# A change to a kernel

A Trainium2 kernel in raw Bass. Each change is traced through the code before it is run; then its result is given, and at the end why.

## The inputs

From the reference program:

~~~python
D_MODEL = 1024
BATCH = 1
SEQ = 512
DEPTH = 2
GRID_W = 64
CTX_LEN = 256
N_MIXERS = 2
EPS = 1e-6
NEG_INF = -1e30
GLA_HEADS = 4
GLA_DK = D_MODEL // 2
GLA_DV = D_MODEL
GLA_HK = GLA_DK // GLA_HEADS
GLA_HV = GLA_DV // GLA_HEADS
GLA_GATE_RANK = 16
GLA_GATE_NORM = 16.0
GLA_CHUNK = 64
GLA_IN = 2 * GLA_DK + 2 * GLA_DV + 2 * GLA_GATE_RANK
SWA_HEADS = 16
SWA_KV_HEADS = 2
SWA_HD = 64
SWA_WINDOW = 128
SWA_BLOCK = 128
SWA_Q = SWA_HEADS * SWA_HD
SWA_KV = SWA_KV_HEADS * SWA_HD
SWA_QKV = SWA_Q + 2 * SWA_KV
ROPE_THETA = 10000.0
FFN_HIDDEN = ((8 * D_MODEL + 3 * 256 - 1) // (3 * 256)) * 256
kernel_name = "hybrid_gla_swa_sink_prefix_dit"
f32 = jnp.float32
_drawn_inputs = setup_inputs
def setup_inputs(seed: int = 0) -> dict:
    key = jax.random.key(seed)
    ks = jax.random.split(key, 20)
    n_gla = (DEPTH + 1) // 2
    n_swa = DEPTH // 2
    D = D_MODEL
    def nrm(k, shape, s):
        return jax.random.normal(k, shape, f32) * s
    return {
        "x": nrm(ks[0], (BATCH, SEQ, D), 1.0),
        "c": nrm(ks[1], (BATCH, D), 1.0),
        "ctx": nrm(ks[2], (BATCH, CTX_LEN, D), 1.0),
        "c_ctx": nrm(ks[3], (D,), 1.0),
        "w_ada": nrm(ks[4], (DEPTH, D, 6 * D), 0.5 * D ** -0.5),
        "b_ada": nrm(ks[5], (DEPTH, 6 * D), 0.01),
        "norm_mix": 1.0 + nrm(ks[6], (DEPTH, D), 0.02),
        "norm_ffn": 1.0 + nrm(ks[7], (DEPTH, D), 0.02),
        "gla_w_in": nrm(ks[8], (n_gla, D, GLA_IN), D ** -0.5),
        "gla_w_gate_up": nrm(ks[9], (n_gla, 2, GLA_GATE_RANK, GLA_DK), GLA_GATE_RANK ** -0.5),
        "gla_b_gate_up": nrm(ks[10], (n_gla, 2, GLA_DK), 0.1),
        "gla_w_o": nrm(ks[11], (n_gla, GLA_DV, D), GLA_DV ** -0.5),
        "gla_o_norm": 1.0 + nrm(ks[12], (n_gla, GLA_HV), 0.02),
        "swa_w_qkv": nrm(ks[13], (n_swa, D, SWA_QKV), D ** -0.5),
        "swa_b_qkv": nrm(ks[14], (n_swa, SWA_QKV), 0.01),
        "swa_w_o": nrm(ks[15], (n_swa, SWA_Q, D), SWA_Q ** -0.5),
        "swa_sinks": nrm(ks[16], (n_swa, SWA_HEADS), 0.5),
        "ffn_w_in": nrm(ks[17], (DEPTH, D, 2 * FFN_HIDDEN), D ** -0.5),
        "ffn_w_out": nrm(ks[18], (DEPTH, FFN_HIDDEN, D), FFN_HIDDEN ** -0.5),
        "norm_final": 1.0 + nrm(ks[19], (D,), 0.02),
    }
def setup_inputs(seed=0):
    import zlib
    import numpy as np
    out = dict(_drawn_inputs(seed))
    spreads = {}
    factors = {'b_ada': 3.748,
     'norm_mix': 6.835,
     'norm_ffn': 6.624,
     'gla_b_gate_up': 6.378,
     'gla_o_norm': 8.0,
     'swa_b_qkv': 37.402,
     'swa_sinks': 8.0,
     'norm_final': 8.071}
    for name, (base, spread) in spreads.items():
        noise = np.random.default_rng([zlib.crc32(name.encode()), seed]).standard_normal(out[name].shape)
        drawn = base * np.exp(spread * noise) if base else spread * noise
        out[name] = __import__('jax').numpy.asarray(drawn.astype(out[name].dtype))
    for name, factor in factors.items():
        out[name] = (out[name] * factor).astype(out[name].dtype)
    return out
~~~

## The kernel

This version passes the check below. Parts that the changes do not touch are left out, as marked.

~~~python
import concourse.bass as bass
import numpy as np
from concourse import mybir
from concourse.alu_op_type import AluOpType as ALU
F32 = mybir.dt.float32
F32R = mybir.dt.float32r
BF16 = mybir.dt.bfloat16
I32 = mybir.dt.int32
U8 = mybir.dt.uint8
ACT = mybir.ActivationFunctionType
AX = mybir.AxisListType
P = 128
D = 1024
DC = D // P
LX, LC = 512, 256
T = LC + LX
# ... lines 17 to 22 left out
GH, GK, GV = 4, 128, 256
# ... lines 24 to 29 left out
NEG = -1e30
QK0, V0, R0, GO0, F0 = 0, 4, 8, 12, 16
FFN_SLABS = FC + 4 * len(PARTS)
KV0 = F0 + FFN_SLABS
Q0 = KV0 + 1
# ... lines 35 to 40 stand in the diff
          gla_w_o, gla_o_norm, swa_w_qkv, swa_b_qkv, swa_w_o, swa_sinks, ffn_w_in, ffn_w_out, norm_final,
          rope_cos, rope_sin, out):
    base = (nc.sbuf_base + 31) // 32 * 32
    nc.alloc_sbuf_tensor("arena", [P, (nc.sbuf_usable_end - base - 64) // 4], F32)
    base = (base + 31) // 32 * 32
    def at(name, offset, shape, dt=F32):
        size = int(np.prod(shape[1:])) * {F32: 4, F32R: 4, I32: 4, BF16: 2, U8: 1}[dt]
        assert base + offset + size <= nc.sbuf_usable_end, name
        return nc.alloc_sbuf_tensor_at(name, shape, dt, offset=base + offset)
    ROW = T * 4
# ... lines 51 to 58 left out
    W = H + 2 * DC * ROW
    SLAB = DC * 256 * 4
# ... lines 61 to 63 left out
    ADA = W + 4 * SLAB
    ada_w = at("ada_w", ADA, [P, DC, 256])
    A = ADA + SLAB
# ... lines 67 to 71 left out
    ada_pre = [at(f"ada_pre{j}", A + j * SLAB, [P, DC, 256]) for j in range(6)]
# ... lines 73 to 75 left out
    y_out = at("y_out", A, [P, 4, D])
    TM = A + 2 * DC * ROW
    tmp = [at(f"tmp{j}", TM + j * ROW, [P, T]) for j in range(4)]
    sq = [at(f"sq{j}", TM + (4 + j) * ROW, [P, T]) for j in range(2)]
    ssq = at("ssq", TM + 6 * ROW, [P, T])
# ... lines 81 to 86 stand in the diff
    ki_f = at("ki_f", TM + 5 * ROW, [P, T])
    kend = at("kend", TM + 6 * ROW, [P, 2, TILES, P])
    r_act = at("r_act", TM + 8 * ROW, [P, 2, T])
    S = at("S", TM + 10 * ROW, [P, 2, 2, GV])
    A_f = at("A_f", TM + 10 * ROW + 4096, [P, 3, P])
# ... lines 92 to 96 left out
    g_whi = at("g_whi", TM + 4096, [P, DC, P], F32R)
    y_rot = at("y_rot", TM, [P, T])
    y_sw = at("y_sw", TM + ROW, [P, LX])
    pr = [at(f"pr{j}", TM + ROW + 2048 + j * 2592, [P, 648]) for j in range(3)]
    pT = at("pT", TM + 12928, [P, 2, 5, 512])
# ... lines 102 to 123 stand in the diff
    eps_t = small("eps_t", [P, 1])
    dec = small("dec", [P, 2, NCH])
    row_max = small("row_max", [P, 4])
    neg_max = small("neg_max", [P, 4])
    den = small("den", [P, 4])
    rden = small("rden", [P, 4])
    sinks = small("sinks", [1, SH])
    ps = nc.alloc_psum_tensor("ps", [P, 8 * 512], F32)
    def bank(b, lo=0, n=512):
        return ps[:, b * 512 + lo:b * 512 + lo + n]
    S67 = bank(6, 256, T)
    def sem(name):
        return nc.alloc_semaphore(name)
    in_vec, in_x, in_ada, in_gw, in_cos = sem("in_vec"), sem("in_x"), [sem(f"in_ada{j}") for j in range(8)], sem("in_gw"), sem("in_cos")
    in_w = [sem("in_w0"), sem("in_w1")]
# ... lines 139 to 145 stand in the diff
    amul_ok, t_ok, hh_ok, h_ok = sem("amul_ok"), sem("t_ok"), sem("hh_ok"), sem("h_ok")
    sg_ok, ah_ok, a_ok = sem("sg_ok"), sem("ah_ok"), sem("a_ok")
    gw_ok, gwh_ok, gwl_ok, gl_done, gl_ok = sem("gw_ok"), sem("gwh_ok"), sem("gwl_ok"), sem("gl_done"), sem("gl_ok")
    z_done, za_ok, ze_ok, zl_ok, zm_ok, ls_ok, cs_ok = (sem(s) for s in ("z_done", "za_ok", "ze_ok", "zl_ok", "zm_ok", "ls_ok", "cs_ok"))
    e1_ok, e2_ok, e3_ok, d3_ok, qd_ok, ke_ok, ki_ok = (sem(s) for s in ("e1_ok", "e2_ok", "e3_ok", "d3_ok", "qd_ok", "ke_ok", "ki_ok"))
    kt_done, kk_ok, a_done, am_ok, as_ok = (sem(s) for s in ("kt_done", "kk_ok", "a_done", "am_ok", "as_ok"))
    kv_done, s_ok, inter_done, core_done = (sem(s) for s in ("kv_done", "s_ok", "inter_done", "core_done"))
    osq_ok, f1_ok, f2_ok, goh_ok, go_ok = (sem(s) for s in ("osq_ok", "f1_ok", "f2_ok", "goh_ok", "go_ok"))
    y_ok, sw_ok, yc_ok, yr_ok, qh_ok, ql_ok, vb_ok, vt_done, vt_ok = (sem(s) for s in (
        "y_ok", "sw_ok", "yc_ok", "yr_ok", "qh_ok", "ql_ok", "vb_ok", "vt_done", "vt_ok"))
    sink_ok, sc_done, mx_ok, nm_ok, ex_ok, rd_ok, pn_ok = (sem(s) for s in ("sink_ok", "sc_done", "mx_ok", "nm_ok", "ex_ok", "rd_ok", "pn_ok"))
    ta_done, tb_done, pa_ok, pb_ok, pv_done, soh_ok, so_ok = (sem(s) for s in (
        "ta_done", "tb_done", "pa_ok", "pb_ok", "pv_done", "soh_ok", "so_ok"))
    yf_ok, yt_done, yo_ok = sem("yf_ok"), sem("yt_done"), sem("yo_ok")
# ... lines 160 to 168 stand in the diff
    def v3(ap, n):
        return ap.rearrange("p (m o) -> p m o", o=1).to_broadcast([ap.shape[0], ap.shape[1], n])
    def seg(b0, chunk, s):
# ... lines 172 to 178 stand in the diff
    block = block_cm.__enter__()
    @block.sync
    def _(sp):
        def load_slab(n, i, pieces, kc=8):
            if n >= 2:
                sp.wait_ge(slab_done, n - 1 + 2 * i)
            for dst, src in pieces(n % 2):
                sp.dma_start(dst, src).then_inc(in_w[n % 2], 16)
        def cols(w, c0, kc=8, r0=0):
# ... lines 188 to 193 left out
        def gate_up(w, f):
            def pieces(s):
                for a in range(2):
                    yield (w_raw[s][:, :, a * P:(a + 1) * P],
# ... lines 198 to 204 stand in the diff
        with nc.allow_non_contiguous_dma(reason="small vectors"):
            sp.dma_start(vec_a[:, :], b_ada.rearrange("l (e p) -> (l e) p", p=P)).then_inc(in_vec, 16)
            r = 0
            for src in (norm_mix.rearrange("l (e p) -> (l e) p", p=P), norm_ffn.rearrange("l (e p) -> (l e) p", p=P),
# ... lines 209 to 213 left out
                sp.dma_start(vec_b[r:r + m, :], src).then_inc(in_vec, 16)
                r += m
            sp.dma_start(sinks[:, :], swa_sinks).then_inc(in_vec, 16)
        sp.dma_start(x_in[:, 0:2, :], ctx_in[0].rearrange("(a p) d -> p a d", p=P)).then_inc(in_x, 16)
        sp.dma_start(x_in[:, 2:TILES, :], x[0].rearrange("(a p) d -> p a d", p=P)).then_inc(in_x, 16)
        for j in range(8):
            sp.dma_start(ada_pre[j][:, :, :], w_ada[0][:, j * 256:(j + 1) * 256].rearrange("(k p) n -> p k n", p=P))\
              .then_inc(in_ada[j], 16)
        for n in range(R0 + 4):
            load_slab(n, 0, cols(gla_w_in[0], n * 256))
            load_unit(n)
            if n == 2:
                sp.wait_ge(gw_ok, 1)
                with nc.allow_non_contiguous_dma(reason="16 gate columns"):
                    for g in range(2):
# ... lines 229 to 231 left out
                        sp.dma_start(g_up[32 * g:32 * g + RANK, :], gla_w_gate_up[0, g]).then_inc(in_gw, 16)
# ... lines 233 to 235 left out
        def ffn(l, n0):
            n = n0
            for f0, fc in PARTS:
# ... lines 239 to 244 left out
                with sp.Fori(0, 2) as i:
                    for e in range(2):
                        load_slab(n + e, i, cols(ffn_w_out[l], i * 512 + e * 256, fc, f0 * P))
                        if has_unit(n):
                            load_unit(units_before(n) + e, i * 2)
                n += 4
        ffn(0, F0)
        sp.dma_start(cosT[:, :], rope_cos).then_inc(in_cos, 16)
        sp.dma_start(sinT[:, :], rope_sin).then_inc(in_cos, 16)
# ... lines 254 to 260 stand in the diff
        for t in range(4):
            sp.wait_ge(yo_ok, t + 1)
            sp.dma_start(out[0, t * P:(t + 1) * P, :], y_out[:, t, :]).then_inc(out_done, 16)
        sp.wait_ge(out_done, 64)
    @block.gpsimd
    def _(pool):
        ready = [0]
        def step(ins):
            ready[0] += 1
            ins.then_inc(const_ok, 1)
            pool.wait_ge(const_ok, ready[0])
        step(pool.memset(ones[:, :], 1.0))
# ... lines 273 to 283 stand in the diff
                step(pool.memset(m[a:a + CHUNK, a:a + CHUNK], 1.0))
            step(pool.affine_select(out=m[:, :], in_=m[:, :], compare_op=ALU.is_ge, fill=0.0, base=0,
# ... lines 286 to 296 stand in the diff
            if n in FREE_BEFORE:
                m = FREE_BEFORE[n]
                pe.wait_ge(out_free[m % 2], m // 2 + 1)
            if n >= 2:
                pe.wait_ge(out_free[s], n // 2 + i)
# ... lines 302 to 307 stand in the diff
                for ch in range(2):
                    blk = slice(ch * P, (ch + 1) * P)
                    for j, (w, r) in enumerate(((w_hi, x_hi), (w_hi, x_lo), (w_lo, x_hi))):
                        for sg in segs:
                            last = mm(seg(b0, ch, sg), w[s][:, k, blk], r(sg), start=(k == 0 and j == 0 and
                                      not (sg == CTX and ch == 1)), stop=(k == kc - 1 and j == 2), skip=(sg == CTX))
            last.then_inc(slab_done, 1)
        def h_in(k):
            return (lambda s: h_hi[:, k, s[0]:s[1]]), (lambda s: h_lo[:, k, s[0]:s[1]])
        def a_in(k):
            return (lambda s: a_hi[:, k, s[0]:s[1]]), (lambda s: a_lo[:, k, s[0]:s[1]])
        def go_in(k):
            return (lambda s: go[:, k // 2, 0, k % 2, s[0]:s[1]]), (lambda s: go[:, k // 2, 1, k % 2, s[0]:s[1]])
# ... lines 321 to 332 stand in the diff
                last = mm(bank(6, 8 + t, 1), lane[:, t * P:(t + 1) * P], ones[:, 0:1], True, True)
            last.then_inc(ss_done, 1)
        def spread(m, tiles, diag):
# ... lines 336 to 338 left out
            mm(bank(7), ones[:, :], diag(2, TILES), True, True).then_inc(bc_done, 1)
        pe.wait_ge(const_ok, N_CONST)
        pe.wait_ge(in_vec, 160)
        pe.transpose(bank(7, 0, 96), vec_a[:, :], ident[0:96, 0:96])
        pe.transpose(bank(7, 96, NVEC - 96), vec_b[:, :], ident[0:NVEC - 96, 0:NVEC - 96]).then_inc(vtp_done, 1)
        pe.wait_ge(in_x, 32)
        for ch in range(DC):
            if ch >= 2:
                pe.wait_ge(x_ok, ch - 1)
            for t in range(TILES):
                f = (ch % 2) * 1024 + 256 + t * P
# ... lines 350 to 362 stand in the diff
            stats_no[0] += 1
            statistics(m, tiles)
            spread(m, tiles, lambda a, b: dgl[:, a:b, :])
        def h_wait(l, per):
            return lambda k: pe.wait_ge(h_ok, H_BASE[l] + per * (k + 1))
# ... lines 368 to 377 stand in the diff
                    last = mm(S67[:, sg[0]:sg[1]], w[:, k, :], r[:, k, sg[0]:sg[1]], k == 0 and j == 0,
                              k == DC - 1 and j == 2)
        last.then_inc(gl_done, 1)
        for n in range(V0, V0 + 4):
            s, b0 = n % 2, slab_banks(n)
# ... lines 383 to 396 stand in the diff
                pe.wait_ge(f2_ok, 2 * h) if d == 0 else pe.wait_ge(f1_ok, h)
            if d == 0:
                pe.wait_ge(mod_ok, R0 + 1 + h)
            elif h == 0:
                pe.wait_ge(out_free[1], V0 // 2 + 2)
# ... lines 402 to 406 left out
            last.then_inc(z_done, 1)
        def k_turn(h, d):
            pe.wait_ge(ke_ok, 2 * h + d + 1)
            if d == 0:
                pe.wait_ge(mod_ok, R0 + 2 + h)
# ... lines 412 to 420 left out
        def core(h):
# ... lines 422 to 441 left out
            pe.wait_ge(out_free[h % 2], (R0 + h) // 2 + 1)
# ... lines 443 to 469 left out
        for h in range(GH):
            before = {5: lambda: (gate_pre(h, 0), gate_pre(h, 1))}
# ... lines 472 to 502 stand in the diff
                done += fc
                def ready(k, done=done, fc=fc):
                    if k in (0, fc - 1):
# ... lines 506 to 514 stand in the diff
        ffn(0, F0, BOTH, 2)
        norm(range(TILES))
        slab(KV0, 0, h_in, BOTH, k_wait=h_wait(2, 2))
        for n in range(Q0, Q0 + 4):
            slab(n, 0, h_in, (LAT,))
            if n == Q0:
                pe.wait_ge(vb_ok, 1)
                for t in range(TILES):
# ... lines 523 to 530 stand in the diff
        def scores(i):
            u, hh = i // 4, i % 4
# ... lines 533 to 549 left out
            nk = 256 + hi - lo
            mm(bank(b0 + 1, nk - 512, 1), ones[0:1, :], sinks[0:1, head:head + 1], nk == 512, True, skip=True)\
                .then_inc(sc_done, 1)
        def turn(i):
            u = i // 4
            b = u // 4
            nb = 2 + (keys(b)[1] - keys(b)[0]) // WB
            pe.wait_ge(pn_ok, i + 1)
            for a, b_, done, half in ((0, 3, ta_done, 0), (3, nb, tb_done, 1)):
                bk = 4 + (2 * i + half) % 3
                if half == 0 and i >= 2:
                    pe.wait_ge(pb_ok, i - 1)
# ... lines 562 to 568 stand in the diff
            lo, hi = keys(b)
            tiles = [0, 1] + list(range(lo // P, hi // P))
# ... lines 571 to 574 left out
            for j, t in enumerate(tiles):
                last = mm(ps[64 * par:64 * par + 64, 7 * 512:8 * 512], v_tok[:, t, g * HD:(g + 1) * HD],
                          pT[:, u % 2, j, :], j == 0, j == len(tiles) - 1)
# ... lines 578 to 592 stand in the diff
            if n == SO0:
                pe.wait_ge(ex_ok, NS)
                pe.wait_ge(pa_ok, NS)
                pe.wait_ge(so_ok, 8)
            slab(n, 0, so_in, (LAT,))
# ... lines 598 to 600 left out
        for t in range(4):
# ... lines 602 to 605 left out
            for ch in range(DC):
                last = pe.transpose(ps[:, (t % 2) * 1024 + ch * P:(t % 2) * 1024 + (ch + 1) * P],
                                    y_fin[:, ch, t * P:(t + 1) * P], ident[:, :])
            last.then_inc(yt_done, 1)
    @block.scalar
    def _(act):
        def split(n, i=0, kc=8):
# ... lines 613 to 618 stand in the diff
            if m >= 2:
                act.wait_ge(sum_ok, m - 1)
# ... lines 621 to 625 left out
        def modulate(l, segs, sh):
            for ch in range(DC):
                for s in segs:
                    m = H_BASE[l] + ch * len(segs) + segs.index(s)
                    act.wait_ge(t_ok, m + 1)
                    act.activation(h_hi[:, ch, s[0]:s[1]], tmp[ch % 2][:, s[0]:s[1]], ACT.Identity,
                                   bias=mods[:, sh + ch, int(s == CTX):int(s == CTX) + 1]).then_inc(hh_ok, 1)
        act.wait_ge(const_ok, N_CONST)
# ... lines 634 to 641 stand in the diff
        modulate(0, BOTH, 0)
        for n in range(QK0, QK0 + 4):
# ... lines 644 to 646 left out
            for ch in range(2):
                for s in BOTH:
# ... lines 649 to 660 stand in the diff
            act.wait_ge(z_done, m + 1)
            if d == 0 and h > 0:
                act.wait_ge(go_ok, 2 * h)
# ... lines 664 to 680 left out
        def keys_in(h, d):
# ... lines 682 to 684 left out
            act.activation(kend[:, d, :, :].rearrange("p t n -> p (t n)"), ps[:, b * 512 + 256:b * 512 + 1024], ACT.Copy).then_inc(kk_ok, 1)
        def head_tail(h):
            deviation(1 + h, GV)
            for v in range(2):
                act.wait_ge(f2_ok, 2 * h + v + 1)
                act.activation(go[:, h, 0, v, :], tmp[1 + 2 * v][:, :], ACT.Copy).then_inc(goh_ok, 1)
        for h in range(GH):
# ... lines 692 to 696 left out
            act.wait_ge(slab_done, n + 1)
            for ch in range(2):
# ... lines 699 to 704 stand in the diff
            act.wait_ge(inter_done, 11 * (h + 1))
            for v in range(2):
                last = act.activation(tmp[v][:, :], ps[:, 3 * 512 + v * T:3 * 512 + (v + 1) * T], ACT.Square)
            last.then_inc(osq_ok, 1)
        head_tail(3)
        for n in range(GO0, F0):
# ... lines 711 to 722 stand in the diff
                    last = act.activation(tmp[s][:, sg[0]:sg[1]], seg(3 * s, 0, sg), ACT.Silu)
# ... lines 724 to 729 stand in the diff
                with act.Fori(0, fc // 2 - last_pair) as i:
                    for e in range(2):
                        up(n + e, i, u, i * 2 + e, 8)
                if last_pair:
                    for e in range(2):
                        up(n + fc - 2 + e, 0, u, fc - 2 + e, 8 if e == 0 else PARTS[2][1])
                n += fc
                u += fc
                if part < 2:
# ... lines 739 to 744 stand in the diff
                            split(n + e + 1, 0, fc if e < 3 else 8)
                        for ch in range(2):
                            squares(f"ffn{l}", 2 * e + ch, a)
                n += 4
        ffn(0, F0, BOTH)
# ... lines 750 to 784 left out
        def keys_n(b):
            return 256 + (min(b + 2, NB) - max(b - 1, 0)) * WB
        def part_b(i):
            u, hh = i // 4, i % 4
            nb = keys_n(u // 4) // P
            act.wait_ge(tb_done, i + 1)
            bk = 4 + (2 * i + 1) % 3
            act.activation(pT[:, u % 2, 3:nb, hh * P:(hh + 1) * P],
                           bank(bk, 0, (nb - 3) * P).rearrange("p (a q) -> p a q", q=P), ACT.Copy).then_inc(pb_ok, 1)
        def out_hi(v):
            b, g = v // 2, v % 2
            act.wait_ge(pv_done, 2 * v + 2)
            act.activation(so_hi[:, 4 * g:4 * g + 4, b * WB:(b + 1) * WB],
                           bank(7).rearrange("p (a q) -> p a q", q=P), ACT.Copy).then_inc(soh_ok, 1)
        for i in range(64):
            nk = keys_n(i // 16)
            act.wait_ge(nm_ok, i + 1)
            if i >= 3:
                act.wait_ge(tb_done, i - 2)
            act.activation(pr[i % 3][:, 0:nk + 1], ps[:, (i % 2) * 1024:(i % 2) * 1024 + nk + 1], ACT.Exp,
                           bias=neg_max[:, i % 4:i % 4 + 1], scale=HD ** -0.5, accum_out=den[:, i % 4:i % 4 + 1])\
               .then_inc(ex_ok, 1)
            if i >= 1:
# ... lines 808 to 814 stand in the diff
        out_hi(7)
        for n in range(SO0, F1):
# ... lines 817 to 822 left out
        for t in range(4):
            act.wait_ge(yt_done, t + 1)
            act.activation(y_out[:, t, :], ps[:, (t % 2) * 1024:(t % 2 + 1) * 1024], ACT.Copy).then_inc(yo_ok, 1)
    @block.vector
    def _(dve):
        def split(n, i=0, kc=8):
            s = n % 2
            dve.wait_ge(whi_ok, n + 1 + 2 * i)
            dve.tensor_tensor(w_lo[s][:, 0:kc, :], w_raw[s][:, 0:kc, :], w_hi[s][:, 0:kc, :].bitcast(F32),
                              ALU.subtract).then_inc(wlo_ok, 1)
# ... lines 833 to 843 left out
        def diagonal(m, dst, t0=0):
# ... lines 845 to 848 left out
            dve.tensor_tensor(dst, idb, v3(rstd[:, t0:TILES], P), ALU.mult).then_inc(dg_ok, 1)
        def normalise(l, m, segs, sc, nw, sh):
            dve.scalar_tensor_tensor(amul[:, :, :], mods[:, sc:sc + 8, :], 1.0, v3(vec[:, nw:nw + 8], 2),
                                     ALU.add, ALU.mult).then_inc(amul_ok, 1)
# ... lines 853 to 856 left out
            def scaled(j):
                ch, s = items[j]
                c_ = int(s == CTX)
                if j >= 2 * len(segs):
                    dve.wait_ge(h_ok, H_BASE[l] + j + 1 - 2 * len(segs))
                dve.scalar_tensor_tensor(tmp[ch % 2][:, s[0]:s[1]], xT[:, ch, s[0]:s[1]], amul[:, ch, c_:c_ + 1],
                                         S67[:, s[0]:s[1]], ALU.mult, ALU.mult).then_inc(t_ok, 1)
            scaled(0)
            for j, (ch, s) in enumerate(items):
                if j + 1 < len(items):
                    scaled(j + 1)
                c_ = int(s == CTX)
                dve.wait_ge(hh_ok, H_BASE[l] + j + 1)
# ... lines 870 to 880 stand in the diff
            s = n % 2
            dve.wait_ge(slab_done, n + 1 + 2 * i)
            for ch in range(2):
                for sg in segs:
# ... lines 885 to 888 left out
                if mark and ch == 0:
                    last.then_inc(x_ok, 1)
            if mark:
                last.then_inc(x_ok, 1)
                dve.wait_ge(x_ok, mark(n))
# ... lines 894 to 896 left out
        dve.wait_ge(const_ok, N_CONST)
        dve.wait_ge(vtp_done, 1)
        dve.tensor_copy(vec[:, :], bank(7, 0, NVEC)).then_inc(vec_ok, 1)
# ... lines 900 to 903 left out
        dve.tensor_scalar(sinks[:, :], sinks[:, :], HD ** 0.5, None, ALU.mult).then_inc(sink_ok, 1)
        for ch in range(DC):
            dve.wait_ge(xt_done, ch + 1)
            f = (ch % 2) * 1024 + 256
            dve.tensor_copy(xT[:, ch, :], ps[:, f:f + T]).then_inc(x_ok, 1)
# ... lines 909 to 917 stand in the diff
        split(0)
        normalise(0, 0, BOTH, 8, V_NMIX, 0)
        dve.wait_ge(h_ok, 16)
        dve.memset(g_w[:, :, :], 0.0).then_inc(gw_ok, 1)
        for n in range(QK0, QK0 + 4):
# ... lines 923 to 939 left out
        def decay(h, d):
# ... lines 941 to 950 left out
            dve.tensor_tensor(tmp[2][:, :], tmp[2][:, :], tmp[1][:, :], ALU.subtract).then_inc(ls_ok, 1)
# ... lines 952 to 958 left out
            dve.tensor_tensor(tmp[2][:, :].rearrange("p (n c) -> p n c", c=CHUNK),
                              c3[:, :, e:e + 1].to_broadcast([P, NCH, CHUNK]), c3, ALU.subtract).then_inc(d3_ok, 1)
# ... lines 961 to 964 left out
            dve.tensor_tensor(tmp[2][:, :], k, tmp[0][:, :], ALU.mult).then_inc(ke_ok, 1)
            dve.wait_ge(e2_ok, m + 1)
            dve.tensor_tensor(ki_f[:, :] if d == 0 else k, k, tmp[3][:, :], ALU.mult).then_inc(ki_ok, 1)
# ... lines 968 to 1003 left out
        def head_tail(h):
# ... lines 1005 to 1007 left out
            for v in range(2):
                dve.scalar_tensor_tensor(tmp[1 + 2 * v][:, :], tmp[1 + 2 * v][:, :], vec[:, V_ON + v:V_ON + v + 1],
                                         S67, ALU.mult, ALU.mult).then_inc(f2_ok, 1)
            for v in range(2):
                dve.wait_ge(goh_ok, 2 * h + v + 1)
                dve.tensor_tensor(go[:, h, 1, v, :], tmp[1 + 2 * v][:, :], go[:, h, 0, v, :].bitcast(F32),
                                  ALU.subtract).then_inc(go_ok, 1)
# ... lines 1015 to 1034 left out
        for n in range(GO0, F0):
            split(n + 1)
            plain(n, "gla", 2 * (n - GO0), 16, BOTH, True)
        def ffn(l, m, n0, segs):
            a = segs[0][0]
# ... lines 1040 to 1045 stand in the diff
                    last = dve.tensor_tensor(tmp[2 + s][:, sg[0]:sg[1]], tmp[s][:, sg[0]:sg[1]], seg(3 * s, 1, sg),
                                             ALU.mult)
                last.then_inc(out_free[s], 1)
# ... lines 1049 to 1051 left out
                dve.tensor_tensor(lo, tmp[2 + s][:, a:T], hi.bitcast(F32), ALU.subtract).then_inc(a_ok, 1)
            normalise(2 * l + 1, m, segs, l * 48 + 32, V_NFFN + 8 * l, l * 48 + 24)
            for part, (f0, fc) in enumerate(PARTS):
# ... lines 1055 to 1060 left out
                if last_pair:
                    for e in range(2):
                        up(n + fc - 2 + e, 0, u + fc - 2 + e, fc - 2 + e, 8 if e == 0 else PARTS[2][1])
                n += fc
                u += fc
                if part < 2:
# ... lines 1067 to 1072 stand in the diff
                else:
                    for e in range(4):
                        if n + e + 1 < N_SLABS:
                            split(n + e + 1, 0, fc if e < 3 else 8)
                        plain(n + e, f"ffn{l}", 2 * e, l * 48 + 40, segs, False)
# ... lines 1078 to 1080 left out
        def turn_halves(f, y):
            dve.wait_ge(y_ok, f + 1)
            dve.tensor_tensor(y, y, cosT[:, :], ALU.mult)
            dve.tensor_tensor(y_sw[:, :], y_sw[:, :], sinT[:, :], ALU.mult).then_inc(yc_ok, 1)
# ... lines 1085 to 1097 left out
        for n in range(Q0, Q0 + 4):
            split(n + 1)
            for ch in range(2):
# ... lines 1101 to 1104 left out
                for r in range(2):
                    dve.wait_ge(qh_ok, 2 + 2 * f + r)
                    dve.tensor_tensor(q_st[64 * (1 - r):64 * (1 - r) + 64, 2 * f + r, :],
                                      y_rot[64 * r:64 * r + 64, 0:LX],
                                      q_st[64 * r:64 * r + 64, 2 * f + r, :].bitcast(F32), ALU.subtract)\
                       .then_inc(ql_ok, 1)
# ... lines 1111 to 1117 stand in the diff
            nk = keys_n(i // 16)
            dve.wait_ge(sc_done, i + 1)
            dve.tensor_reduce(row_max[:, i % 4:i % 4 + 1], ps[:, (i % 2) * 1024:(i % 2) * 1024 + nk + 1], AX.X, ALU.max)\
# ... lines 1121 to 1124 left out
        def part_a(i):
# ... lines 1126 to 1129 left out
            bk = 4 + (2 * i) % 3
            dve.tensor_copy(pT[:, u % 2, 0:3, hh * P:(hh + 1) * P], bank(bk, 0, 384).rearrange("p (a q) -> p a q", q=P))\
               .then_inc(pa_ok, 1)
        def out_lo(v):
# ... lines 1134 to 1136 left out
            dve.tensor_tensor(so_lo[dst], bank(7).rearrange("p (a q) -> p a q", q=P), so_hi[dst].bitcast(F32),
                              ALU.subtract).then_inc(so_ok, 1)
        maxima(0)
# ... lines 1140 to 1154 stand in the diff
        for n in range(SO0, F1):
            split(n + 1)
# ... lines 1157 to 1160 left out
        for ch in range(DC):
            dve.scalar_tensor_tensor(y_fin[:, ch, :], xT[:, ch, LC:T], vec[:, V_NFIN + ch:V_NFIN + ch + 1], bank(7),
                                     ALU.mult, ALU.mult).then_inc(yf_ok, 1)
# ... lines 1164 to 1189 left out
~~~

## The check

Each version is built for the chip and then run in the instruction-level simulator with its race detector on. The run must end, and the outputs must be finite and agree with the reference within bounds. A version can fail by a data race, a semaphore race, a deadlock, NaN or inf, wrong values, a read of memory that it has not written, or a refusal by the build. The simulator fills memory that was never written with NaN and refuses most reads of bytes that still belong to an earlier tile.

## Change 1, to the kernel above

~~~diff
--- before.py
+++ after.py
@@ -35,6 +35,7 @@
 SO0 = Q0 + 4
 F1 = SO0 + 4
 N_SLABS = F1 + FFN_SLABS
+N_UNITS = 2 * 6 * D // 256 - 8
 V_BADA, V_NMIX, V_NFFN, V_NFIN, V_BG, V_ON, V_BQ, V_C, V_CC = 0, 96, 112, 128, 136, 144, 146, 156, 164
 NVEC = 172
 def trunk(nc, x, c, ctx_in, c_ctx, w_ada, b_ada, norm_mix, norm_ffn, gla_w_in, gla_w_gate_up, gla_b_gate_up,
@@ -81,6 +82,9 @@
     dgl = at("dgl", TM + 7 * ROW, [P, TILES, P])
     ada_pre.append(ada_w)
     ada_pre.append(at("ada_pre7", TM + 9 * ROW, [P, DC, 256]))
+    pre_row = at("pre_row", TM, [2, 2048])
+    ada_hi = at("ada_hi", TM + 8 * ROW, [P, DC, 256], F32R)
+    ada_lo = at("ada_lo", ADA, [P, DC, 256], F32R)
     vec_a = at("vec_a", TM + 8 * ROW, [96, P])
     vec_b = at("vec_b", TM + 8 * ROW + 512, [NVEC - 96, P])
     qd_f = at("qd_f", TM + 4 * ROW, [P, T])
@@ -102,22 +106,26 @@
     cosT = at("cosT", TM + 33408, [P, LX])
     sinT = at("sinT", TM + 35456, [P, LX])
     vT = at("vT", TM + 37504, [P, T])
+    dgp = at("dgp", TM + 40576, [P, 2, P])
+    ident_b = at("ident_b", TM + 41600, [P, P], BF16)
+    m_prev = at("m_prev", TM + 41856, [P, P], BF16)
+    m_next = at("m_next", TM + 42112, [P, P], BF16)
     off = [TM + 43008]
     def small(name, shape, dt=F32):
-        size = int(np.prod(shape[1:])) * {F32: 4, BF16: 2, U8: 1}[dt]
+        size = int(np.prod(shape[1:])) * {F32: 4, F32R: 4, BF16: 2, U8: 1}[dt]
         off[0] += (size + 31) // 32 * 32
         return at(name, off[0] - (size + 31) // 32 * 32, shape, dt)
     ident = small("ident", [P, P])
     ones = small("ones", [P, P])
-    ident_b = small("ident_b", [P, P], BF16)
-    m_prev = small("m_prev", [P, P], BF16)
-    m_next = small("m_next", [P, P], BF16)
     m_fwd = small("m_fwd", [P, P])
     m_bwd = small("m_bwd", [P, P])
     resets = small("resets", [P, T], U8)
     vec = small("vec", [P, NVEC])
     mods = small("mods", [P, 96, 2])
     cT = small("cT", [P, DC, 2])
+    cT4 = small("cT4", [P, DC, 4], F32R)
+    u_row = small("u_row", [4, 256])
+    sel = small("sel", [4, 2])
     amul = small("amul", [P, DC, 2])
     std = small("std", [P, TILES])
     rstd = small("rstd", [P, TILES])
@@ -139,7 +147,9 @@
     in_unit, out_done = sem("in_unit"), sem("out_done")
     whi_ok, wlo_ok, slab_done = sem("whi_ok"), sem("wlo_ok"), sem("slab_done")
     out_free = [sem("out_free0"), sem("out_free1")]
-    ada_done, mod_ok = sem("ada_done"), sem("mod_ok")
+    ada_done, row_ok, turned, mod_ok = sem("ada_done"), sem("row_ok"), sem("turned"), sem("mod_ok")
+    pre_done, pre_ok, uhi_ok, ulo_ok, c4h_ok, c4_ok, band_ok = (sem(s) for s in (
+        "pre_done", "pre_ok", "uhi_ok", "ulo_ok", "c4h_ok", "c4_ok", "band_ok"))
     const_ok, resets_ok, vtp_done, vec_ok, c_ok, xt_done = sem("const_ok"), sem("resets_ok"), sem("vtp_done"), sem("vec_ok"), sem("c_ok"), sem("xt_done")
     x_ok, sq_ok, sum_ok, ssq_ok = sem("x_ok"), sem("sq_ok"), sem("sum_ok"), sem("ssq_ok")
     ss_done, std_ok, rs_ok, dg_ok, bc_done = sem("ss_done"), sem("std_ok"), sem("rs_ok"), sem("dg_ok"), sem("bc_done")
@@ -160,9 +170,9 @@
     X_BASE = {"pre": 0, "gla": 8, "ffn0": 16, "swa": 24, "ffn1": 32}
     H_BASE = {0: 0, 1: 16, 2: 32, 3: 48}
     def units_before(n):
-        return min(n, 36) + max(0, min(n - Q0, 4))
+        return min(n, N_UNITS)
     def has_unit(n):
-        return n < 36 or Q0 <= n < Q0 + 4
+        return n < N_UNITS
     FREE_BEFORE = {9: 8, 10: 9, 11: 10, 12: 11}
     def slab_banks(n):
         return 0 if R0 <= n < GO0 else 3 * (n % 2)
@@ -172,7 +182,8 @@
         if chunk == 0:
             return ps[:, b0 * 512 + 256 + s[0]:b0 * 512 + 256 + s[1]]
         return bank(b0, 0, LC) if s == CTX else bank(b0 + 2)
-    N_CONST = 17
+    N_CONST = 15
+    N_BAND = 5
     S_F = list(range(NCH))
     S_B = [3, 2, 1, 0] + list(range(NCH - 1, 3, -1))
     block_cm = nc.Block()
@@ -198,7 +209,10 @@
                            w[:, bass.ds(a * FFN + f * P, P)].rearrange("(k p) n -> p k n", p=P))
             return pieces
         def load_unit(a, i=0):
-            sp.wait_ge(ada_done, a + 1 + i)
+            if a == 0:
+                sp.wait_ge(pre_done, 8)
+            else:
+                sp.wait_ge(ada_done, a + i)
             l, e = (0, 8 + a) if a < 16 else (1, a - 16)
             sp.dma_start(ada_w[:, :, :], w_ada[l][:, bass.ds((e + i) * 256, 256)].rearrange("(k p) n -> p k n", p=P))\
               .then_inc(in_unit, 16)
@@ -254,7 +268,6 @@
         load_slab(KV0, 0, cols(swa_w_qkv[0], 1024))
         for n in range(Q0, Q0 + 4):
             load_slab(n, 0, cols(swa_w_qkv[0], (n - Q0) * 256))
-            load_unit(units_before(n))
         for n in range(SO0, F1):
             load_slab(n, 0, cols(swa_w_o[0], (n - SO0) * 256))
         ffn(1, F1)
@@ -273,11 +286,10 @@
         step(pool.memset(ident[:, :], 0.0))
         step(pool.affine_select(out=ident[:, :], in_=ident[:, :], compare_op=ALU.not_equal, fill=1.0, base=0,
                                 pattern=[[-1, P]], channel_multiplier=1))
-        step(pool.tensor_copy(ident_b[:, :], ident[:, :]))
-        for m, sgn in ((m_prev, 1), (m_next, -1)):
-            step(pool.memset(m[:, :], 0.0))
-            step(pool.affine_select(out=m[:, :], in_=m[:, :], compare_op=ALU.is_ge, fill=NEG, base=0,
-                                    pattern=[[sgn, P]], channel_multiplier=-sgn))
+        step(pool.memset(sel[:, :], 0.0))
+        for base in (0, -2):
+            step(pool.affine_select(out=sel[:, :], in_=sel[:, :], compare_op=ALU.not_equal, fill=1.0, base=base,
+                                    pattern=[[-1, 2]], channel_multiplier=1))
         for m, sgn in ((m_fwd, 1), (m_bwd, -1)):
             step(pool.memset(m[:, :], 0.0))
             for a in (0, CHUNK):
@@ -286,11 +298,20 @@
                                     pattern=[[sgn, P]], channel_multiplier=-sgn))
         step(pool.memset(eps_t[:, :], EPS))
         assert ready[0] == N_CONST, ready[0]
+        pool.wait_ge(z_done, 2 * GH)
+        pool.tensor_copy(ident_b[:, :], ident[:, :]).then_inc(band_ok, 1)
+        done = 1
+        for m, sgn in ((m_prev, 1), (m_next, -1)):
+            pool.memset(m[:, :], 0.0).then_inc(band_ok, 1)
+            pool.wait_ge(band_ok, done + 1)
+            pool.affine_select(out=m[:, :], in_=m[:, :], compare_op=ALU.is_ge, fill=NEG, base=0,
+                               pattern=[[sgn, P]], channel_multiplier=-sgn).then_inc(band_ok, 1)
+            done += 2
     @block.tensor
     def _(pe):
         def mm(o, w, r, start, stop, skip=False):
             return pe.matmul(o, w, r, start=start, stop=stop, skip_group_check=skip)
-        def slab(n, i, rhs, segs, kc=8, before={}, k_wait=None):
+        def slab(n, i, rhs, segs, kc=8, before={}, k_wait=None, turns=None):
             s = n % 2
             b0 = slab_banks(n)
             pe.wait_ge(wlo_ok, n + 1 + 2 * i)
@@ -302,6 +323,8 @@
             for k in range(kc):
                 if k in before:
                     before[k]()
+                if k == 2 and turns is not None:
+                    unit_turn(turns, 2 * i)
                 if k_wait:
                     k_wait(k)
                 x_hi, x_lo = rhs(k)
@@ -321,12 +344,24 @@
         def so_in(k):
             return (lambda s: so_hi[:, k, s[0] - LC:s[1] - LC]), (lambda s: so_lo[:, k, s[0] - LC:s[1] - LC])
         def unit(a, i=0):
-            pe.wait_ge(in_unit, 16 * (a + 1) + i * 16)
             pe.wait_ge(mod_ok, a + 1 + i)
+            if a < F0:
+                pe.wait_ge(in_unit, 16 * (a + 1) + i * 16)
+                for k in range(DC):
+                    last = mm(ps[0:2, 6 * 512:6 * 512 + 256], cT[:, k, :], ada_w[:, k, :], k == 0, k == DC - 1)
+            else:
+                pe.wait_ge(ulo_ok, a - F0 + 1 + i)
+                for k in range(DC):
+                    for w in (ada_hi, ada_lo):
+                        last = mm(ps[0:4, 6 * 512:6 * 512 + 256], cT4[:, k, :], w[:, k, :], k == 0 and w is ada_hi,
+                                  k == DC - 1 and w is ada_lo)
+            last.then_inc(ada_done, 1)
+        def unit_turn(a, i=0):
+            pe.wait_ge(row_ok, a + 1 + i)
+            m = 2 if a < F0 else 4
             for e in range(2):
-                for k in range(DC):
-                    last = mm(bank(6, 2 * e, 2), ada_w[:, k, e * P:(e + 1) * P], cT[:, k, :], k == 0, k == DC - 1)
-            last.then_inc(ada_done, 1)
+                last = mm(bank(6, 2 * e, 2), u_row[0:m, e * P:(e + 1) * P], sel[0:m, :], True, True)
+            last.then_inc(turned, 1)
         def statistics(m, tiles, lane=ssq):
             pe.wait_ge(ssq_ok, m + 1)
             for t in tiles:
@@ -350,13 +385,21 @@
                 last = pe.transpose(ps[:, f:f + P], x_in[:, t, ch * P:(ch + 1) * P], ident[:, :])
             last.then_inc(xt_done, 1)
         pe.wait_ge(c_ok, 1)
-        for j in range(8):
-            pe.wait_ge(in_ada[j], 16)
-            for e in range(2):
+        pe.wait_ge(vec_ok, 1)
+        pe.wait_ge(x_ok, DC - 1)
+        for j in range(9):
+            if j < 8:
+                pe.wait_ge(in_ada[j], 16)
                 for k in range(DC):
-                    last = mm(bank(5, 4 * j + 2 * e, 2), ada_pre[j][:, k, e * P:(e + 1) * P], cT[:, k, :],
+                    last = mm(ps[0:2, 2048 + 256 * j:2048 + 256 * (j + 1)], cT[:, k, :], ada_pre[j][:, k, :],
                               k == 0, k == DC - 1)
-        last.then_inc(ada_done, 1)
+                last.then_inc(pre_done, 1)
+            if j > 0:
+                pe.wait_ge(pre_ok, j)
+                for e in range(2):
+                    last = mm(bank(0, 4 * j - 4 + 2 * e, 2), pre_row[0:2, 256 * (j - 1) + e * P:256 * (j - 1) + (e + 1) * P],
+                              sel[0:2, :], True, True)
+        last.then_inc(turned, 1)
         stats_no = [0]
         def norm(tiles):
             m = stats_no[0]
@@ -368,10 +411,10 @@
         norm(range(TILES))
         BOTH = (CTX, LAT)
         for n in range(QK0, QK0 + 4):
-            slab(n, 0, h_in, BOTH, k_wait=h_wait(0, 2) if n == 0 else None)
+            slab(n, 0, h_in, BOTH, k_wait=h_wait(0, 2) if n == 0 else None, turns=n - 1 if n > 0 else None)
             unit(n)
         pe.wait_ge(gwl_ok, 1)
-        pe.wait_ge(mod_ok, QK0 + 5)
+        pe.wait_ge(row_ok, V0)
         for k in range(DC):
             for j, (w, r) in enumerate(((g_whi, h_hi), (g_whi, h_lo), (g_wlo, h_hi))):
                 for sg in BOTH:
@@ -383,14 +426,16 @@
             pe.wait_ge(wlo_ok, n + 1)
             pe.wait_ge(out_free[s], n // 2)
             for t in range(TILES):
+                if t == 1:
+                    if n == V0:
+                        pe.wait_ge(gl_ok, 1)
+                    unit_turn(n - 1)
                 blk = slice(t * P, (t + 1) * P)
                 for k in range(DC):
                     for j, (xx, w) in enumerate(((h_hi, w_hi), (h_hi, w_lo), (h_lo, w_hi))):
                         last = mm(ps[:, b0 * 512 + t * 256:b0 * 512 + (t + 1) * 256], xx[:, k, blk], w[s][:, k, :],
                                   k == 0 and j == 0, k == DC - 1 and j == 2)
             last.then_inc(slab_done, 1)
-            if n == V0:
-                pe.wait_ge(gl_ok, 1)
             unit(n)
         def gate_pre(h, d):
             if h > 0:
@@ -472,31 +517,35 @@
             if h > 0:
                 before[1] = tail_stats(h - 1)
                 before[3] = tail_spread(h - 1)
-            slab(R0 + h, 0, h_in, BOTH, before=before)
+            slab(R0 + h, 0, h_in, BOTH, before=before, turns=R0 - 1 if h == 0 else None)
             pe.wait_ge(zm_ok, 2 * h + 1)
             unit(R0 + h)
+            unit_turn(R0 + h)
             k_turn(h, 0)
             k_turn(h, 1)
             core(h)
         tail_stats(3)()
         tail_spread(3)()
         for n in range(GO0, F0):
-            slab(n, 0, go_in, BOTH, k_wait=(lambda k: pe.wait_ge(go_ok, k + 1)) if n == GO0 else None)
+            slab(n, 0, go_in, BOTH, k_wait=(lambda k: pe.wait_ge(go_ok, k + 1)) if n == GO0 else None,
+                 turns=n - 1 if n > GO0 else None)
             unit(n)
+        unit_turn(F0 - 1)
         def ffn(l, n0, segs, per):
             n, done = n0, l * FC
             for part, (f0, fc) in enumerate(PARTS):
                 lead = 0
                 if part == 0:
                     for e in range(2):
-                        slab(n + e, 0, h_in, segs, k_wait=h_wait(2 * l + 1, per) if e == 0 else None)
+                        slab(n + e, 0, h_in, segs, k_wait=h_wait(2 * l + 1, per) if e == 0 else None,
+                             turns=n if e and has_unit(n) else None)
                         if has_unit(n):
                             unit(units_before(n) + e)
                     lead = 1
                 m = n + 2 * lead
                 with pe.Fori(0, fc // 2 - lead) as i:
                     for e in range(2):
-                        slab(m + e, i, h_in, segs)
+                        slab(m + e, i, h_in, segs, turns=m + e - 1 if has_unit(n) else None)
                         if has_unit(n):
                             unit(units_before(m) + e, i * 2)
                 n += fc
@@ -506,9 +555,11 @@
                         pe.wait_ge(a_ok, done - (k == 0))
                 with pe.Fori(0, 2) as i:
                     for e in range(2):
-                        slab(n + e, i, a_in, segs, kc=fc, k_wait=ready)
+                        slab(n + e, i, a_in, segs, kc=fc, k_wait=ready, turns=n + e - 1 if has_unit(n) else None)
                         if has_unit(n):
                             unit(units_before(n) + e, i * 2)
+                if n + 4 == N_UNITS:
+                    unit_turn(N_UNITS - 1)
                 n += 4
         pe.wait_ge(mod_ok, F0 + 1)
         norm(range(TILES))
@@ -523,8 +574,6 @@
                     f = 6 * 512 + 256 + t * P
                     last = pe.transpose(ps[:, f:f + P], vT[:, t * P:(t + 1) * P], ident[:, :])
                 last.then_inc(vt_done, 1)
-                pe.wait_ge(vt_ok, 1)
-            unit(units_before(n))
         def keys(b):
             lo, hi = max(b - 1, 0), min(b + 2, NB)
             return LC + lo * WB, LC + hi * WB
@@ -562,7 +611,7 @@
                 if half == 1 and i >= 1:
                     pe.wait_ge(pa_ok, i)
                 for t in range(a, b_):
-                    last = pe.transpose(bank(bk, (t - a) * P, P), pr[i % 3][:, t * P:(t + 1) * P], ident[:, :])
+                    last = mm(bank(bk, (t - a) * P, P), pr[i % 3][:, t * P:(t + 1) * P], dgp[:, i % 2, :], True, True)
                 last.then_inc(done, 1)
         def weighted(u):
             b, g, par = u // 4, (u // 2) % 2, u % 2
@@ -578,15 +627,16 @@
             last.then_inc(pv_done, 1)
         pe.wait_ge(ql_ok, 17)
         pe.wait_ge(sink_ok, 1)
-        pe.wait_ge(mod_ok, 41)
+        pe.wait_ge(band_ok, N_BAND)
+        pe.wait_ge(vt_ok, 1)
         NS = 64
         scores(0)
         scores(1)
         for i in range(NS):
-            turn(i)
             if i + 2 < NS:
                 scores(i + 2)
-            if i % 4 == 0 and i > 0:
+            turn(i)
+            if i % 4 == 1 and i > 1:
                 weighted(i // 4 - 1)
         weighted(15)
         for n in range(SO0, F1):
@@ -613,6 +663,13 @@
             s = n % 2
             act.wait_ge(in_w[s], 32 * (n // 2 + 1) + 32 * i)
             act.activation(w_hi[s][:, 0:kc, :], w_raw[s][:, 0:kc, :], ACT.Copy).then_inc(whi_ok, 1)
+        def unit_split(a, i=0):
+            act.wait_ge(in_unit, 16 * (a + 1) + i * 16)
+            act.activation(ada_hi[:, :, :], ada_w[:, :, :], ACT.Copy).then_inc(uhi_ok, 1)
+        def unit_row(a, i=0):
+            act.wait_ge(ada_done, a + 1 + i)
+            m = 2 if a < F0 else 4
+            act.activation(u_row[0:m, :], ps[0:m, 6 * 512:6 * 512 + 256], ACT.Copy).then_inc(row_ok, 1)
         def squares(stage, ch, a):
             m = X_BASE[stage] + ch
             act.wait_ge(x_ok, m + 1)
@@ -634,8 +691,14 @@
         act.wait_ge(vec_ok, 1)
         act.activation(cT[:, :, 0], vec[:, V_C:V_C + 8], ACT.Silu)
         act.activation(cT[:, :, 1], vec[:, V_CC:V_CC + 8], ACT.Silu).then_inc(c_ok, 1)
+        act.wait_ge(c_ok, 1)
+        act.activation(cT4[:, :, 0:2], cT[:, :, :], ACT.Copy).then_inc(c4h_ok, 1)
         for ch in range(DC):
             squares("pre", ch, 0)
+        for j in range(8):
+            act.wait_ge(pre_done, j + 1)
+            act.activation(pre_row[:, 256 * j:256 * (j + 1)], ps[0:2, 2048 + 256 * j:2048 + 256 * (j + 1)], ACT.Copy)\
+               .then_inc(pre_ok, 1)
         split(0)
         deviation(0, D)
         BOTH = (CTX, LAT)
@@ -649,12 +712,14 @@
                     f = 2 * n + ch
                     last = act.activation(gla_q[:, f % 4, f // 4, s[0]:s[1]], seg(b0, ch, s), ACT.Copy)
             last.then_inc(out_free[n % 2], 1)
+            unit_row(n)
         act.wait_ge(in_gw, 64)
         act.activation(g_whi[:, :, :], g_w[:, :, :], ACT.Copy).then_inc(gwh_ok, 1)
         act.wait_ge(gl_done, 1)
         act.activation(g_low[:, :], ps[0:48, 6 * 512 + 256:8 * 512], ACT.Copy).then_inc(gl_ok, 1)
         for n in range(V0, V0 + 4):
             split(n + 1)
+            unit_row(n)
         def decay(h, d):
             m = 2 * h + d
             b = 6 if d == 0 else 3
@@ -699,6 +764,7 @@
                 for s in BOTH:
                     last = act.activation(r_act[:, ch, s[0]:s[1]], seg(0, ch, s), ACT.Silu)
             last.then_inc(out_free[n % 2], 1)
+            unit_row(n)
             keys_in(h, 0)
             decay(h, 1)
             keys_in(h, 1)
@@ -711,12 +777,15 @@
             split(n + 1)
             for ch in range(2):
                 squares("gla", 2 * (n - GO0) + ch, 0)
+            unit_row(n)
         deviation(5, D)
         def ffn(l, n0, segs):
             a = segs[0][0]
             n, u = n0, l * FC
             def up(n, i, u, fu, kc):
                 split(n + 1, i, kc)
+                if has_unit(n):
+                    unit_split(n, i * 2)
                 s = n % 2
                 act.wait_ge(slab_done, n + 1 + 2 * i)
                 for sg in segs:
@@ -724,6 +793,8 @@
                 last.then_inc(sg_ok, 1)
                 act.wait_ge(out_free[s], n // 2 + 1 + i)
                 act.activation(a_hi[:, bass.ds(fu, 1), a:T].rearrange("p o t -> p (o t)"), tmp[2 + s][:, a:T], ACT.Copy).then_inc(ah_ok, 1)
+                if has_unit(n):
+                    unit_row(n, i * 2)
             modulate(2 * l + 1, segs, l * 48 + 24)
             for part, (f0, fc) in enumerate(PARTS):
                 last_pair = 1 if part == 2 else 0
@@ -739,6 +810,9 @@
                     with act.Fori(0, 2) as i:
                         for e in range(2):
                             split(n + e + 1, i)
+                            if has_unit(n):
+                                unit_split(n + e, i * 2)
+                                unit_row(n + e, i * 2)
                 else:
                     for e in range(4):
                         if n + e + 1 < N_SLABS:
@@ -808,7 +882,7 @@
                 if (i - 1) // 4 >= 2:
                     act.wait_ge(pv_done, (i - 1) // 4 - 1)
                 part_b(i - 1)
-            if i % 8 == 2 and i > 8:
+            if i % 8 == 3 and i > 8:
                 out_hi(i // 8 - 1)
         act.wait_ge(pv_done, 14)
         part_b(63)
@@ -870,11 +944,13 @@
                 dve.scalar_tensor_tensor(h_lo[:, ch, s[0]:s[1]], tmp[ch % 2][:, s[0]:s[1]],
                                          mods[:, sh + ch, c_:c_ + 1], h_hi[:, ch, s[0]:s[1]].bitcast(F32),
                                          ALU.add, ALU.subtract).then_inc(h_ok, 1)
+        def unit_split(a, i=0):
+            dve.wait_ge(uhi_ok, a - F0 + 1 + i)
+            dve.tensor_tensor(ada_lo[:, :, :], ada_w[:, :, :], ada_hi[:, :, :].bitcast(F32), ALU.subtract)\
+               .then_inc(ulo_ok, 1)
         def store_unit(a, i=0):
-            dve.wait_ge(ada_done, a + 2 + i)
+            dve.wait_ge(turned, a + 2 + i)
             e = 16 + 2 * a + i * 2
-            if a >= 16:
-                assert 16 + 2 * 16 == 48
             dve.tensor_tensor(mods[:, bass.ds(e, 2), :], bank(6, 0, 4).rearrange("p (e m) -> p e m", m=2),
                               v3(vec[:, bass.ds(V_BADA + e, 2)], 2), ALU.add).then_inc(mod_ok, 1)
         def residual(n, i, segs, gate, d0, mark):
@@ -909,9 +985,11 @@
             if ch >= 1:
                 sum_square("pre", ch - 1, 0, False)
         sum_square("pre", DC - 1, 0, True)
-        dve.wait_ge(ada_done, 1)
+        dve.wait_ge(c4h_ok, 1)
+        dve.tensor_tensor(cT4[:, :, 2:4], cT[:, :, :], cT4[:, :, 0:2].bitcast(F32), ALU.subtract).then_inc(c4_ok, 1)
+        dve.wait_ge(turned, 1)
         dve.wait_ge(vec_ok, 1)
-        dve.tensor_tensor(mods[:, 0:16, :], bank(5, 0, 32).rearrange("p (e m) -> p e m", m=2),
+        dve.tensor_tensor(mods[:, 0:16, :], bank(0, 0, 32).rearrange("p (e m) -> p e m", m=2),
                           v3(vec[:, 0:16], 2), ALU.add).then_inc(mod_ok, 1)
         dve.wait_ge(mod_ok, 1)
         BOTH = (CTX, LAT)
@@ -1040,6 +1118,8 @@
             n, u = n0, l * FC
             def up(n, i, u, fu, kc):
                 split(n + 1, i, kc)
+                if has_unit(n):
+                    unit_split(n, i * 2)
                 s = n % 2
                 dve.wait_ge(sg_ok, u + 1 + i * 2)
                 for sg in segs:
@@ -1067,6 +1147,8 @@
                     with dve.Fori(0, 2) as i:
                         for e in range(2):
                             split(n + e + 1, i)
+                            if has_unit(n):
+                                unit_split(n + e, i * 2)
                             residual(n + e, i, segs, l * 48 + 40, i * 4 + 2 * e, None)
                             if has_unit(n):
                                 store_unit(units_before(n) + e, i * 2)
@@ -1111,7 +1193,6 @@
                 if n == Q0 and ch == 1:
                     dve.wait_ge(vt_done, 1)
                     dve.tensor_copy(v_tok[:, :, :].rearrange("p t n -> p (t n)"), S67).then_inc(vt_ok, 1)
-            store_unit(units_before(n))
         def keys_n(b):
             return 256 + (min(b + 2, NB) - max(b - 1, 0)) * WB
         def maxima(i):
@@ -1140,15 +1221,16 @@
         for i in range(64):
             if i + 1 < 64:
                 maxima(i + 1)
-            nk = keys_n(i // 16)
             dve.wait_ge(ex_ok, i + 1)
             dve.reciprocal(rden[:, i % 4:i % 4 + 1], den[:, i % 4:i % 4 + 1]).then_inc(rd_ok, 1)
             dve.wait_ge(rd_ok, i + 1)
-            dve.tensor_scalar(pr[i % 3][:, 0:nk], pr[i % 3][:, 0:nk], rden[:, i % 4:i % 4 + 1], None, ALU.mult)\
+            if i >= 2:
+                dve.wait_ge(tb_done, i - 1)
+            dve.tensor_scalar(dgp[:, i % 2, :], ident[:, :], rden[:, i % 4:i % 4 + 1], None, ALU.mult)\
                .then_inc(pn_ok, 1)
             if i >= 1:
                 part_a(i - 1)
-            if i % 8 == 3 and i > 8:
+            if i % 8 == 4 and i > 8:
                 out_lo(i // 8 - 1)
         part_a(63)
         out_lo(7)
~~~

### Trace

1. Hunks, in order.
   - `N_UNITS` becomes 48 - 8 = 40.
   - New SBUF: `pre_row`, `ada_hi`, `ada_lo` (same bytes as `ada_w`), `dgp`, `cT4`, `u_row`, `sel`. `ident_b`, `m_prev` and `m_next` move to TM+41600..42368.
   - New semaphores: `row_ok`, `turned`, `pre_done`, `pre_ok`, `uhi_ok`, `ulo_ok`, `c4h_ok`, `c4_ok`, `band_ok`.
   - `units_before`/`has_unit` drop the Q slabs. N_CONST is 15 and N_BAND is 5. `load_unit` waits change.
   - Pool builds `sel` early and the band masks after `z_done`.
   - PE: `unit` now writes rows in bank 6 and `unit_turn` turns them. The preamble writes banks 4..7 and turns into bank 0.
   - ACT gains `unit_split`, `unit_row` and the copies into `pre_row`. DVE gains `unit_split`, and `store_unit` waits on `turned`.
   - Attention scales through `dgp`, with the `scores`/`turn` order swapped.

2. Pool counts. `ones` 1, `ident` 2, `sel` 1 + 2, two masks of 4 each, `eps_t` 1: total 15, equal to `N_CONST`. For the bands, 1 + 2 + 2 = 5. The wait `band_ok >= done + 1` is 2, then 4, and each value needs every earlier increment. `sel` gets a one where p - j = 0 and where p - j - 2 = 0, so row m selects column m % 2, which is right for both 2 and 4 rows. PE waits `band_ok, N_BAND` before `scores(0)`. Who held TM+41600 earlier is in left-out lines; the wait `z_done, 2 * GH` covers all eight gate products.

3. Preamble on PE, run by hand. Before it, `vec_ok >= 1` frees bank 7 and `x_ok >= 7` frees banks 0 and 1 (ch 6 uses floats 256..1024; ch 7 uses 1280..2048, banks 2 and 3). The outputs are `ps[0:2, 2048 + 256 * j:2048 + 256 * (j + 1)]`.
   - j=0: floats 2048..2304, bank 4, first half. `pre_done` becomes 1.
   - j=1: waits `in_ada[1]` only, then writes floats 2304..2560, bank 4, second half. `pre_ok >= 1` is waited only after these matmuls.
   - j=3: writes the second half of bank 5 with only `pre_ok >= 2` behind it.
   - j=7: writes the second half of bank 7 with `pre_ok >= 6` behind it.

4. ACT beside it. `act.wait_ge(pre_done, j + 1)` lets ACT read `ps[0:2, 2048:2304]` as soon as j=0 is done. Does anything order that read with PE's j=1 matmuls? PE's only new condition is a DMA semaphore, and ACT needs only `pre_done >= 1`. So nothing does: PE may write bank 4, partitions 0..1, while ACT reads bank 4, partitions 0..1. The columns differ, but the Trainium skill's PSUM page says a TensorE write and a ScalarE read in one bank and quadrant collide whatever the columns, and that the rule is to guard by bank and quadrant. The same pair recurs for j=2/3, 4/5 and 6/7.

5. Could a DMA order close it? The eight loads have separate semaphores and are issued ahead. While PE waits for `c_ok`, `vec_ok` and `x_ok`, several may land, so j=1 can start right behind j=0. ACT also runs eight `squares` first, which can delay its read into j=1. This is a real unordered pair, not closed by any printed line. The printed code elsewhere takes the care lacking here: `gl_ok` is waited before `unit_turn` touches bank 6, and `row_ok, V0` before the gate product touches it.

6. Bank 0 turns and `mods`: `pre_ok, j` precedes each read of `pre_row`, and `turned` reaches 1 after j=8. DVE then reads `bank(0, 0, 32)`, 8 * 4 = 32 floats. `pre_row` at TM..TM+8192 lies under `tmp`, which `normalise` first writes after `mod_ok`.

7. Units. `load_unit(a)` waits `ada_done >= a + i`, meaning unit a-1 has been multiplied; a=0 waits `pre_done >= 8`, which frees `ada_pre[6]` = `ada_w`. For a = 16: ACT waits `in_unit >= 272`, 17 loads; DVE waits `uhi_ok >= 1` and subtracts in place into `ada_lo`; PE waits `ulo_ok >= 1`. The next `ada_hi` write needs `in_unit` of load a+1, which needs `ada_done` a+1. `ada_hi` ends at TM+32768, below `cosT` at TM+33408.

8. `cT4` is read by PE without a wait on `c4_ok`. Its DVE write precedes the DVE instruction raising `ulo_ok` on the same strict FIFO queue, and `c4h_ok` orders the ACT half before that.

9. Turn order. `turned` is 1 + units, so `store_unit(a)` waits a+2, matching. `unit_turn` follows `row_ok`, so ACT's bank 6 read is over; `unit(a)` waits `mod_ok >= a + 1`, so DVE's bank 6 read is over. The last unit, 39, is turned at `n + 4 == N_UNITS`, provided the first two parts hold 16 `gate_up` slabs (`PARTS` is left out).

10. Could DVE hang in `store_unit(3)`? It needs `turned >= 5`, which comes in slab V0 at t == 1, after PE waits `gwl_ok`. Whether DVE raises `gwl_ok` before or after that store is in lines 923 to 939, left out, so no finding rests on it.

11. Attention. `pn_ok` follows `ex_ok` on DVE, so `pr` is written before `turn`. `dgp[i % 2]` waits `tb_done >= i - 1`, so turn i-2 is over. i=0 and 1 need no wait. At i=9 PE runs `weighted(1)`, ACT's `out_hi(0)` at i=11 needs `pv_done >= 2`, and DVE's `out_lo(0)` comes at i=12: no cycle in the printed lines. `vt_ok` guards bank 6 before the turns.

12. Weighing. The bank 4..7 overlap is met first, in the preamble, rests on printed lines alone, and is unordered at four places. The possible hang of step 10 is unproven and later. Values look right otherwise. The forecast is a PSUM bank conflict between PE's writes and ACT's copies into `pre_row`.

Verdict before the run: it fails with a data race (chance of passing: 30 in 100).

### Result

The version failed with a data race.

~~~text
PsumBankConflict: PSUM bank conflict (core 0): Activation READ(ps) and the earlier PE WRITE(ps) both use PSUM bank 4, partitions 0-31, and nothing orders them: the earlier instruction is PE instruction #66 and engine Activation is only synchronized with PE instructions through #58.
Prior Instruction I-959 :  PE Matmult out=[dt.float32@ps_set+2304:[[4096, 2], [1, 256]]] in=[dt.float32@ada_pre1_69_set+1792:[[2048, 128], [1, 256]], dt.float32@cT_124_set+14:[[16, 128], [1, 2]]] start_tensor_calc=False stop_tensor_calc=True tile_size=(128, 32) tile_position=(0, 0)  update:S[pre_done]++1
Current Instruction I-7897 : ACT Activation wait:S[pre_done]>=1 out=[dt.float32@pre_row_87_set:[[2048, 2], [1, 256]]] in=[dt.float32@ps_set+2048:[[4096, 2], [1, 256]], 0, 1, 0] func=ActivationFunctionType.Copy  update:S[pre_ok]++1
~~~

## Trying a fix

Step 4 found this. The message's PE write, ps+2304 from ada_pre1, is j=1; Activation's read, ps+2048, is j=0. Its wait pre_done>=1 covers PE only through #58, not #66. Neighbouring units need different banks; cycling four banks mends all four pairs and keeps the overlap.

~~~diff
--- before.py
+++ after.py
@@ -392,5 +392,6 @@
                 pe.wait_ge(in_ada[j], 16)
                 for k in range(DC):
-                    last = mm(ps[0:2, 2048 + 256 * j:2048 + 256 * (j + 1)], cT[:, k, :], ada_pre[j][:, k, :],
+                    f = 2048 + 512 * (j % 4) + 256 * (j // 4)
+                    last = mm(ps[0:2, f:f + 256], cT[:, k, :], ada_pre[j][:, k, :],
                               k == 0, k == DC - 1)
                 last.then_inc(pre_done, 1)
@@ -698,5 +699,6 @@
         for j in range(8):
             act.wait_ge(pre_done, j + 1)
-            act.activation(pre_row[:, 256 * j:256 * (j + 1)], ps[0:2, 2048 + 256 * j:2048 + 256 * (j + 1)], ACT.Copy)\
+            f = 2048 + 512 * (j % 4) + 256 * (j // 4)
+            act.activation(pre_row[:, 256 * j:256 * (j + 1)], ps[0:2, f:f + 256], ACT.Copy)\
                .then_inc(pre_ok, 1)
         split(0)
~~~

Unit j now lies in bank 4 + j % 4. Before PE writes unit j it has passed pre_ok >= j - 1, so only the read of unit j - 1, in another bank, can still run. Reuse at j + 4 is covered too. Banks 4 to 7 and all counts stay. The remaining risk is step 10: store_unit(3) may wait for a turn behind gwl_ok, an order in left-out DVE lines. Chance of passing: 66 in 100.

The patched version passed the check.

The run confirms that the bank conflict is gone in the simulator and that step 10's possible hang does not occur there; the patched version was not run on a chip. The patch cures the fault and adds no wait. PE can still multiply one unit while ACT copies the one before. A wait on `pre_ok` before each odd unit would also do, at the price of that overlap within a pair.

## Why change 1 failed

The deciding rule comes from the Trainium skill's PSUM page: order accesses by bank and quadrant, even at disjoint columns. Before the change, PE wrote all eight units into bank 5 and raised `ada_done` once, after the last matmul, and DVE read the bank only behind that count.

A chip would be harmed whenever the two overlap: the same page reports `PSUM_COLLISION` and mostly wrong data for a TensorE write against a ScalarE read. This kernel on a chip: not run.

The trace in hindsight. The forecast before the run was right. Steps 3 and 4 decided it, and both hold. The count of four places also holds: rows 0/1, 2/3, 4/5 and 6/7.

Step 10 left a hang open because of left-out lines. The patched version keeps those waits and its run ended, so in the simulator there is no such hang. Step 2 left the earlier holder of the `ident_b` bytes to unseen lines, and step 9 rested on the unprinted `PARTS`; the patched version keeps both and passed. Step 8 rests on queue order rather than on a wait on `c4_ok`, and the patched version has that too.

To carry over. When a change makes one engine drain PSUM piece by piece while PE goes on to the next piece, map each piece to its 2 KiB bank and its 32-partition quadrants, and check that PE's write is ordered after the drain of every earlier piece that shares both. Disjoint columns do not separate them; another bank or another quadrant does.
